# A change to a kernel

A Trainium2 kernel in raw Bass. Each change is traced through the code before it is run; then its result is given, and at the end why.

## The inputs

From the reference program:

~~~python
D_MODEL = 1024
BATCH = 1
SEQ = 256
DEPTH = 2
CHUNK = 64
Q_BLOCK = 128
EPS = 1e-6
MASK_VALUE = -1e30
TINY = 1e-30
H_A = 4
DK_A = D_MODEL // 16
DV_A = 2 * DK_A
ROT_DIM = DK_A // 4
ROPE_THETA = 500000.0
H_B = 4
DK_B = D_MODEL // 16
DV_B = D_MODEL // 16
C_WIDTH = D_MODEL // 4
CONV_WIDTH = 3
D_MIX = H_A * DV_A + H_B * DV_B + C_WIDTH
SPLIT_SIZES = (H_A * 2 * DK_A, H_A * 2 * DK_A, H_A * DV_A,
               H_B * DK_B, H_B * DK_B, H_B * DV_B, H_B * DV_B,
               C_WIDTH, C_WIDTH, C_WIDTH)
D_IN = H_A * (4 * DK_A + DV_A) + H_B * (2 * DK_B + 2 * DV_B) + 3 * C_WIDTH
N_GROUPS = 4
EXPERTS_PER_GROUP = 8
N_EXPERTS = N_GROUPS * EXPERTS_PER_GROUP
TOP_K_INNER = 2
D_EXPERT = D_MODEL // 2
MOE_BLOCK = 256
kernel_name = "hymba_style_hybrid_diffattn_hgrn2_shortconv_hmoe"
_drawn_inputs = setup_inputs
def setup_inputs(seed: int = 0) -> dict:
    key = jax.random.key(seed)
    ks = jax.random.split(key, 24)
    f32 = jnp.float32
    def nrm(k, shape, scale):
        return jax.random.normal(k, shape, f32) * scale
    def gain(k, shape):
        return 1.0 + 0.02 * jax.random.normal(k, shape, f32)
    x = jax.random.normal(ks[0], (BATCH, SEQ, D_MODEL), f32)
    offsets = jax.random.randint(ks[1], (BATCH, 1), 0, 64, dtype=jnp.int32) * CHUNK
    positions = (offsets + jnp.arange(SEQ, dtype=jnp.int32)[None, :]).astype(jnp.int32)
    return {
        "x": x,
        "positions": positions,
        "norm_mix_g": gain(ks[2], (DEPTH, D_MODEL)),
        "w_in": nrm(ks[3], (DEPTH, D_MODEL, D_IN), D_MODEL ** -0.5),
        "attn_q_norm_g": gain(ks[4], (DEPTH, DK_A)),
        "attn_k_norm_g": gain(ks[5], (DEPTH, DK_A)),
        "lambda_q1": nrm(ks[6], (DEPTH, DK_A), 0.1),
        "lambda_k1": nrm(ks[7], (DEPTH, DK_A), 0.1),
        "lambda_q2": nrm(ks[8], (DEPTH, DK_A), 0.1),
        "lambda_k2": nrm(ks[9], (DEPTH, DK_A), 0.1),
        "attn_subln_g": gain(ks[10], (DEPTH, DV_A)),
        "hgrn_lower_bounds": nrm(ks[11], (DEPTH, H_B * DK_B), 0.5),
        "hgrn_norm_g": gain(ks[12], (DEPTH, DV_B)),
        "conv_w": nrm(ks[13], (DEPTH, CONV_WIDTH, C_WIDTH), CONV_WIDTH ** -0.5),
        "w_out": nrm(ks[14], (DEPTH, D_MIX, D_MODEL), D_MIX ** -0.5),
        "norm_ffn_g": gain(ks[15], (DEPTH, D_MODEL)),
        "router_group_w": nrm(ks[16], (DEPTH, D_MODEL, N_GROUPS), D_MODEL ** -0.5),
        "router_group_b": nrm(ks[17], (DEPTH, N_GROUPS), 0.01),
        "router_expert_w": nrm(ks[18], (DEPTH, D_MODEL, N_EXPERTS), D_MODEL ** -0.5),
        "router_expert_b": nrm(ks[19], (DEPTH, N_EXPERTS), 0.01),
        "expert_w_gate": nrm(ks[20], (DEPTH, N_EXPERTS, D_MODEL, D_EXPERT), D_MODEL ** -0.5),
        "expert_w_up": nrm(ks[21], (DEPTH, N_EXPERTS, D_MODEL, D_EXPERT), D_MODEL ** -0.5),
        "expert_w_down": nrm(ks[22], (DEPTH, N_EXPERTS, D_EXPERT, D_MODEL), D_EXPERT ** -0.5),
    }
def setup_inputs(seed=0):
    import zlib
    import numpy as np
    out = dict(_drawn_inputs(seed))
    spreads = {}
    factors = {'attn_k_norm_g': 2.931,
     'hgrn_lower_bounds': 2.819,
     'hgrn_norm_g': 4.457,
     'router_group_b': 14.993,
     'router_expert_b': 10.726,
     'lambda_q2': 3.245,
     'attn_subln_g': 3.07,
     'norm_ffn_g': 3.719}
    for name, (base, spread) in spreads.items():
        noise = np.random.default_rng([zlib.crc32(name.encode()), seed]).standard_normal(out[name].shape)
        drawn = base * np.exp(spread * noise) if base else spread * noise
        out[name] = __import__('jax').numpy.asarray(drawn.astype(out[name].dtype))
    for name, factor in factors.items():
        out[name] = (out[name] * factor).astype(out[name].dtype)
    return out
~~~

## The kernel

This version passes the check below. Parts that the changes do not touch are left out, as marked.

~~~python
import math
from contextlib import ExitStack
import numpy as np
import concourse.bass as bass
from concourse import mybir
F32 = mybir.dt.float32
I32 = mybir.dt.int32
U32 = mybir.dt.uint32
ALU = mybir.AluOpType
ACT = mybir.ActivationFunctionType
AX = mybir.AxisListType.X
ds = bass.ds
P = 128
CONSTS = 45
IDENT_MADE = 13
# ... lines 16 to 24 stand in the diff
        self.sem, self.per, self.credit = sem, per, credit
    def after(self, turn, n):
        return turn * self.per + (n + self.credit)
class Chain:
    def __init__(self, signal, turn):
        self.own, self.turn, self.sem, self.n = signal, turn, signal.sem, 0
    def step(self):
        self.n += 1
        return self.sem
    def last(self):
        return self.own.after(self.turn, self.n)
    def end(self):
        assert self.n == self.own.per, (self.sem, self.n, self.own.per)
def hybrid_trunk(nc, a, out):
    DEPTH, D = a["norm_mix_g"].shape
    SEQ = a["x"].shape[1]
    D_IN = a["w_in"].shape[2]
    TI = SEQ // P
    KT = D // P
    DK = a["attn_q_norm_g"].shape[1]
    DV = a["attn_subln_g"].shape[1]
    HA = 4
    HC = 2 * HA
    HALF = DK // 8
    DB = a["hgrn_norm_g"].shape[1]
    HB = 4
    HP = HB * DB // P
    CW = a["conv_w"].shape[2]
    NG = a["router_group_w"].shape[2]
    NE = a["router_expert_w"].shape[2]
# ... lines 55 to 59 left out
    CAP = 32
    UG = 4
# ... lines 62 to 68 stand in the diff
    LN_CUT = 2.0 ** -60
    assert TI == 2 and KT == 8 and HP == 2 and CW == 2 * P and DE == 4 * P
    ctx = ExitStack()
    with ctx:
        def sb(name, shape, dt=F32):
            return ctx.enter_context(nc.sbuf_tensor(name, shape, dt))
        def sig(name, per, credit=0):
# ... lines 76 to 82 stand in the diff
        before = sb("before", [P, P])
        ones = sb("ones", [P, P])
        iota = sb("iota", [P, P])
# ... lines 86 to 96 left out
        gffn = sb("gffn", [P, DEPTH, KT])
# ... lines 98 to 103 left out
        work = sb("work", [P, 19, 512])
        hg = work[:, 0:6, :]
        u = work[:, 6:19, :]
# ... lines 107 to 117 stand in the diff
        bq, bf, aq, cbT, ccT, cxT = u[:, 0, :], u[:, 1, :], u[:, 2:6, :], u[:, 10, :], u[:, 11, :], u[:, 12, :]
# ... lines 119 to 127 left out
        xg = u[:, 2:4, :].rearrange("p a (k c) -> p (a k) c", c=P)
        ye = u[:, 4:6, :].rearrange("p a n -> p (a n)")
        ye_last = u[:, 10, 0:2 * P]
        sel = u[:, 6, 0:TI * P].rearrange("p (i c) -> p i c", i=TI)
        gat = u[:, 6, TI * P:2 * TI * P].rearrange("p (i c) -> p i c", i=TI)
        gtmp = u[:, 7, 0:TI * P].rearrange("p (i c) -> p i c", i=TI)
        gatT = u[:, 7, TI * P:2 * TI * P]
        gtmp_first = u[:, 8, 0:TI * P].rearrange("p (i c) -> p i c", i=TI)
        spread, spreadT = gtmp, u[:, 7, 0:TI * P]
        gat_both = u[:, 7, :]
# ... lines 138 to 151 left out
        picks = rt[:, 256:256 + TI * NE].rearrange("p (i n) -> p i n", i=TI)
# ... lines 153 to 157 left out
        counts = rt2[:, 416:416 + NE]
# ... lines 159 to 161 left out
        ssq, rstd = col(0, 2), col(4, 2)
# ... lines 163 to 168 left out
        codes, gates = col(128, 4), col(132, 4)
# ... lines 170 to 190 left out
        psum = ctx.enter_context(nc.psum_tensor("psum", [P, 8, 512], F32))
        bank = [psum[:, i, :] for i in range(8)]
# ... lines 193 to 200 left out
        PROJ_BANK = dict(aq0=7, bq=5, bf=6, ak0=7, ak1=6, aq1=4, bi0=6, cc=4, av0=2, cb=0, bi1=2, cx=1, av1=5)
        ROW_OF = dict(aq0=2, aq1=3, ak0=4, ak1=5, av0=6, av1=7, bi0=8, bi1=9, cb=10, cc=11, cx=12)
# ... lines 203 to 205 left out
        SCORE_BANKS = ((5, 3), (3, 5, 6, 7))
# ... lines 207 to 213 stand in the diff
        LAST = [SET_C, SET_B, SET_A, SET_C]
        PLACES = FIRST + SECOND + LATER * (GROUPS - 3) + LAST[0:UG - 1] + [LAST[UG - 1][0:1]]
# ... lines 216 to 220 left out
        def slot(s):
            if s == IN_MAPS:
                return maps[:, :, :].rearrange("p m n -> p (m n)")
# ... lines 224 to 236 stand in the diff
        pos_in, rows_in, out_done = sig("pos_in", 0), sig("rows_in", 0), sig("out_done", 0)
        const_ok = sig("const_ok", CONSTS)
        settled = sig("settled", 0)
        dve_p = sig("dve_p", 0)
# ... lines 241 to 247 stand in the diff
        early_part = [sig(f"early_part{n}", 16) for n in range(3)]
        gate_read = sig("gate_read", 2)
# ... lines 250 to 257 stand in the diff
        z_diff, z_exp, z_ok = sig("z_diff", 8), sig("z_exp", 8), sig("z_ok", 8)
# ... lines 259 to 263 left out
        oa_sq, oa_ok, oat_ps, oat_sb = sig("oa_sq", 2), sig("oa_ok", 2), sig("oat_ps", 2), sig("oat_sb", 2)
# ... lines 265 to 274 left out
        rank_ps, count_ps, routed = sig("rank_ps", 1), sig("count_ps", 1), sig("routed", 1)
        class Experts:
            def __init__(self, t, full):
                self.dve = sig(t + "dve", DVE_G, 1)
                self.gat_ok = sig(t + "gat_ok", 1)
                self.sel_ok, self.gath_ps, self.xg_ok = sig(t + "sel_ok", 1), sig(t + "gath_ps", 2), sig(t + "xg_ok", 2)
# ... lines 281 to 287 stand in the diff
        extra = Experts("x_", xring_full)
        block = ctx.enter_context(nc.Block())
        IN_TURN = [(part, i) for i in range(UG) for part in ("up", "down")]
# ... lines 291 to 296 stand in the diff
        def extra_groups(e, l):
# ... lines 298 to 300 left out
            prior = e.value_load(xinfo[0:1, l:l + 1, 1:2], min_val=0, max_val=DEPTH * MAXX // UG)
# ... lines 302 to 311 left out
        def rows(name):
# ... lines 313 to 317 left out
        def _(e):
# ... lines 319 to 324 left out
            def first_section(l):
# ... lines 326 to 328 left out
                tiles = ring[:, s, 0:KT * width].rearrange("p (k n) -> p k n", k=KT)
# ... lines 330 to 357 left out
            for l in range(DEPTH):
# ... lines 359 to 366 left out
                def half_down(dst, s, ex, half):
                    src = a["expert_w_down"][l:l + 1, ds(ex, 1)].rearrange("l e (p j) n -> p (l e j) n", p=P)
                    e.dma_start(dst, src[:, 2 * half:2 * half + 2, :]).then_inc(ring_full[s].sem, 16)
                def unit(full, S, turn, i, ex, at=LATER, back=2):
                    sg, su, sd = placed(l, at[i])
# ... lines 372 to 376 left out
                first = l * GROUPS
# ... lines 378 to 414 left out
                full = ring_full[IN_ROWS].sem
# ... lines 416 to 418 left out
                e.dma_start(masks[:, :, :].rearrange("p (k m) n -> p k (m n)", k=2), up[:, 5:7, :]).then_inc(full, 16)
# ... lines 420 to 425 stand in the diff
                e.wait_ge(log_ps.sem, log_ps.after(l, 1))
                half_down(hT[:, :, :].rearrange("p (j k) t -> p j (k t)", j=2), IN_HT, 3, 0)
# ... lines 428 to 431 left out
                e.wait_ge(gate_read.sem, gate_read.after(l, 2))
# ... lines 433 to 440 stand in the diff
                e.wait_ge(main.ye_ps.sem, main.ye_ps.after(first, 3))
# ... lines 442 to 444 left out
                e.wait_ge(main.gu_ps.sem, main.gu_ps.after(first + 1, 1))
# ... lines 446 to 448 left out
                e.wait_ge(main.ye_ps.sem, main.ye_ps.after(first + 1, 1))
                part(ring_full, seven[2], 7, 2)
                with e.Fori(2, GROUPS - 1) as g:
                    for i in range(UG):
                        unit(ring_full, main, l * GROUPS + g, i, g * UG + i)
# ... lines 454 to 464 stand in the diff
                    unit(ring_full, main, last, i, (GROUPS - 1) * UG + i, LAST, 3)
                sg, su, sd = placed(l, LAST[UG - 1])
                e.wait_ge(main.gu_ps.sem, main.gu_ps.after(last, UG - 3))
                part(ring_full, sg, NE - 1, 0)
                w_up = a["expert_w_up"][l:l + 1, NE - 1:NE].rearrange("l e (p k) n -> p (l e k n)", k=KT)
                for half in range(2):
                    c = slice(half * SLOT // 2, half * SLOT // 2 + SLOT // 2)
                    e.dma_start(slot(su)[:, c], w_up[:, c]).then_inc(up_half[half].sem, 16)
# ... lines 473 to 482 left out
        def _(e):
# ... lines 484 to 577 left out
        def _(e):
            T = nc.tensor
# ... lines 580 to 586 left out
            def transposed_rows(i, rows):
                for half in range(2):
                    for k in range(4):
                        last = T.transpose(bank[2 * i + half][:, k * P:k * P + P], rows[:, 4 * half + k, :], ident[:, :])
                    last.then_inc(ht_ps.sem, 1)
            def gate_transposes(S, turn, spread_too=False):
# ... lines 593 to 608 stand in the diff
                S = main
# ... lines 610 to 613 left out
                sg, su, sd = slots[i]
                W = [slot(n).rearrange("p (k n) -> p k n", k=KT) for n in (sg, su)]
                def half_up(part, ks):
                    for k in ks:
                        for j in range(4):
                            last = T.matmul(bank[LAST_GU[part]][CAP * j:CAP * j + CAP, 0:P],
                                            xg[:, k, CAP * i:CAP * i + CAP], W[part][:, k, P * j:P * j + P],
                                            start=(k == 0), stop=(k == KT - 1))
# ... lines 622 to 638 stand in the diff
                    if j % 2 == 0:
                        e.wait_ge(down_half[j // 2].sem, down_half[j // 2].after(l, 16))
                    for q in range(4):
# ... lines 642 to 656 stand in the diff
                    expert_units(S, turn, order[0:2], slots, loaded, True)
                    gate_transposes(S, turn)
                    expert_units(S, turn, order[2:], slots, loaded, True)
# ... lines 660 to 662 left out
                e.wait_ge(S.gat_sb.sem, S.gat_sb.after(turn, 1))
                e.wait_ge(S.ye_act.sem, S.ye_act.after(turn, 4))
# ... lines 665 to 672 stand in the diff
                    if part == "up":
# ... lines 674 to 694 left out
                        last.then_inc(S.gu_ps.sem, 1)
                        continue
                    e.wait_ge(S.act_ok.sem, S.act_ok.after(turn, i + 1))
                    if i:
# ... lines 699 to 708 stand in the diff
                                            down[j][:, 2 * P * q:2 * P * q + 2 * P], start=(j == 0), stop=(j == 3))
                    last.then_inc(S.ye_ps.sem, 1)
            for l in range(DEPTH):
# ... lines 712 to 762 left out
                def scores(i):
                    e.wait_ge(qkt_sb.sem, qkt_sb.after(l, 2 * i + 2))
                    n = (i + 1) * P
                    for hd in range(HA):
                        for c in range(2):
                            at, o = (c, hd * n) if i == 0 else (2 * c + hd // 2, hd % 2 * n)
# ... lines 769 to 924 left out
# ... lines 925 to 944 stand in the diff
                    experts(main, l * GROUPS + g, IN_TURN, later, turn_loaded(g))
# ... lines 946 to 952 stand in the diff
        def _(e):
            A = nc.scalar.activation
            def experts(S, turn, order):
# ... lines 956 to 967 stand in the diff
                e.wait_ge(S.ye_ps.sem, S.ye_ps.after(turn, UG))
                A(ye_last[0:P // 2, :], bank[5][0:P // 2, 0:2 * P], ACT.Copy).then_inc(S.ye_act.sem, 1)
            def expert_units(S, turn, order):
                for part, i in order:
                    if part == "up":
                        e.wait_ge(S.gu_ps.sem, S.gu_ps.after(turn, i + 1))
                        A(sil[i % 2], bank[GU_BANK[i % 2]][:, 0:P], ACT.Exp, scale=-1.0).then_inc(S.gu_exp.sem, 1)
# ... lines 975 to 979 left out
            for l in range(DEPTH):
# ... lines 981 to 984 left out
                def copy_out(name):
                    e.wait_ge(proj_ps.sem, proj_ps.after(l, projected(name)))
                    dst, src = u[:, ROW_OF[name], :], bank[PROJ_BANK[name]][:, :]
# ... lines 988 to 1016 left out
                def softmax_exp(i):
# ... lines 1018 to 1021 left out
                    for m in range(HC):
                        at, o = (m // HA, m % HA * n) if i == 0 else (m // 2, m % 2 * n)
                        last = A(sm[:, m, 0:n], bank[SCORE_BANKS[i][at]][:, o:o + n], ACT.Exp, bias=negmax[:, i * HC + m:i * HC + m + 1],
                                 scale=DK ** -0.5, accum_out=denom[:, i * HC + m:i * HC + m + 1])
# ... lines 1026 to 1107 left out
                A(mixT[:, 4:6, :], bank[OBT_BANK][:, :].rearrange("p (c t) -> p c t", c=2), ACT.Copy).then_inc(obt_sb.sem, 1)
                oat_out(1)
# ... lines 1110 to 1117 stand in the diff
                last.then_inc(exp_g.sem, 1)
                e.wait_ge(top_e.sem, top_e.after(l, 1))
                A(edif, edif, ACT.Exp).then_inc(exp_e.sem, 1)
                experts(main, l * GROUPS, OVERLAPPED)
                with e.Fori(1, GROUPS - 1) as g:
                    experts(main, l * GROUPS + g, IN_TURN)
# ... lines 1124 to 1130 stand in the diff
        def _(e):
# ... lines 1132 to 1138 stand in the diff
                e.wait_ge(pro_pe.sem, 1)
# ... lines 1140 to 1145 left out
                TT(lbl, pcol[:, 0:DEPTH * HP].rearrange("p (l h) -> p l h", l=DEPTH), lbm.unsqueeze(1).to_broadcast([P, DEPTH, HP]), ALU.subtract).then_inc(prologue.step(), 1)
# ... lines 1147 to 1161 left out
            def rotations():
# ... lines 1163 to 1186 left out
                TS(turn_n, angc, math.pi, -2 * math.pi, ALU.is_gt, ALU.mult).then_inc(prol.step(), 1)
# ... lines 1188 to 1190 left out
                TS(angc, angc, PI, -PI, ALU.min, ALU.max).then_inc(prologue.step(), 1)
            def experts(S, turn, order, codes, l, chain_turn, meanwhile=None, prepare=None):
                c = Chain(S.dve, chain_turn)
# ... lines 1194 to 1203 stand in the diff
                e.wait_ge(main.dve.sem, main.dve.after(l * (GROUPS - 1) + GROUPS - 2, DVE_G))
                gathered(S, turn, codes, l, c, None, None, True)
                expert_units(S, turn, LAST_TURN, c)
                (gate, up), r = (bank[b][:, 0:P] for b in LAST_GU), silr[i % 2]
                e.wait_ge(S.gu_exp.sem, S.gu_exp.after(turn, UG))
                TS(r, sil[i % 2], 1.0, None, ALU.add).then_inc(c.step(), 1)
# ... lines 1210 to 1213 left out
                e.wait_ge(S.gu_ps.sem, S.gu_ps.after(turn, UG))
                e.wait_ge(c.sem, c.last())
                TT(actv[i % 2], up, r, ALU.mult).then_inc(c.step(), 1)
# ... lines 1217 to 1248 stand in the diff
                if spread_too:
                    TT(gat, gat, other, ALU.add).then_inc(c.step(), 1)
# ... lines 1251 to 1255 left out
                else:
                    TT(gat, gat, other, ALU.add).then_inc(S.gat_ok.sem, 1)
# ... lines 1258 to 1264 stand in the diff
            def expert_units(S, turn, order, c):
                for part, i in order:
                    if part == "up":
                        gu, r = bank[GU_BANK[i % 2]], silr[i % 2]
                        e.wait_ge(S.gu_exp.sem, S.gu_exp.after(turn, i + 1))
                        TS(r, sil[i % 2], 1.0, None, ALU.add).then_inc(c.step(), 1)
# ... lines 1271 to 1280 left out
                    e.wait_ge(S.ye_ps.sem, S.ye_ps.after(turn, i + 1))
                    for q in range(2, 4):
                        last = V.tensor_copy(ye[CAP * i:CAP * i + CAP, 2 * P * q:2 * P * q + 2 * P], bank[5][CAP * q:CAP * q + CAP, 0:2 * P])
# ... lines 1284 to 1290 stand in the diff
                    if plus:
                        STT(v, sums, 1.0 / n, plus[0], ALU.mult, ALU.add).then_inc(c.step(), 1)
                        STT(vh, sums, -0.5 / n, plus[1], ALU.mult, ALU.add).then_inc(c.step(), 1)
                    else:
                        TS(v, sums, 1.0 / n, EPS, ALU.mult, ALU.add).then_inc(c.step(), 1)
                        TS(vh, sums, -0.5 / n, -0.5 * EPS, ALU.mult, ALU.add).then_inc(c.step(), 1)
                    if other:
# ... lines 1298 to 1304 stand in the diff
                        if m == 1:
                            STT(w, dst, vh, dst, ALU.mult, ALU.mult).then_inc(c.step(), 1)
                        else:
                            TT(w, dst, dst, ALU.mult).then_inc(c.step(), 1)
# ... lines 1309 to 1321 stand in the diff
                    TT(hT[:, 4 * half:4 * half + 4, i * P:i * P + P], bank[n % 4][:, :].rearrange("p (k c) -> p k c", k=4),
                       gain[:, l, 4 * half:4 * half + 4].unsqueeze(2).to_broadcast([P, 4, P]), ALU.mult).then_inc(ht_sb.sem, 1)
# ... lines 1324 to 1340 left out
                def residual(i):
                    for half in range(2):
                        e.wait_ge(op_ps.sem, op_ps.after(l, 2 * i + half + 1))
                        xs = x[:, i, half * 512:half * 512 + 512]
# ... lines 1345 to 1413 left out
                def scaled(n):
# ... lines 1415 to 1422 left out
                    for hh in range(2):
                        rows = slice(64 * hh, 64 * hh + 64)
# ... lines 1425 to 1576 left out
                for i in range(TI):
# ... lines 1578 to 1585 stand in the diff
                V.memset(lg[:, :, NE + NG:NE + 8], -3.0e38).then_inc(c.step(), 1)
                for i in range(TI):
                    STT(lg[:, i, 0:NE + NG], logits[:, i, 0:NE + NG], rstd[:, i:i + 1], rb[:, l, :], ALU.mult, ALU.add).then_inc(c.step(), 1)
# ... lines 1589 to 1630 left out
                def gate_values():
                    e.wait_ge(exp_g.sem, exp_g.after(l, 1))
                    e.wait_ge(exp_e.sem, exp_e.after(l, 1))
                    TS(gates[:, TI:2 * TI], edif, 1.0, None, ALU.add).then_inc(c.step(), 1)
# ... lines 1635 to 1637 left out
                    V.reciprocal(gates[:, 0:TI], gates[:, TI:2 * TI]).then_inc(c.step(), 1)
# ... lines 1639 to 1645 stand in the diff
                    e.wait_ge(c.sem, c.last())
                    TT(over, counts.unsqueeze(2).to_broadcast([P, NE, SEQ // CAP - 1]),
                       thr_cap.unsqueeze(1).to_broadcast([P, NE, SEQ // CAP - 1]), ALU.is_gt).then_inc(c.step(), 1)
# ... lines 1649 to 1651 left out
                    V.tensor_tensor_scan(out=upto, data0=ones[:, 0:NE], data1=units, initial=0.0, op0=ALU.mult, op1=ALU.add).then_inc(c.step(), 1)
# ... lines 1653 to 1681 left out
                count, prior = extra_groups(e, l)
# ... lines 1683 to 1706 left out
~~~

## The check

Each version is built for the chip and then run in the instruction-level simulator with its race detector on. The run must end, and the outputs must be finite and agree with the reference within bounds. A version can fail by a data race, a semaphore race, a deadlock, NaN or inf, wrong values, a read of memory that it has not written, or a refusal by the build. The simulator fills memory that was never written with NaN and refuses most reads of bytes that still belong to an earlier tile.

## Change 1, to the kernel above

~~~diff
--- before.py
+++ after.py
@@ -16,9 +16,9 @@
 MASKS = 23
 ONES_MADE = 3
 WARM_UP = 8
-DVE_M = 217
-DVE_G = 24
-DVE_LAST = 26
+DVE_M = 219
+DVE_G = 25
+DVE_LAST = 27
 POOL_M = 2
 class Signal:
     def __init__(self, sem, per, credit=0):
@@ -62,7 +62,7 @@
     GROUPS = NE // UG
     MAXX = SEQ * NK // CAP
     R = 6
-    AHEAD, XTRA, IN_MAPS, IN_WORK, IN_HT, IN_ROWS = R, R + 1, R + 2, R + 3, R + 4, R + 5
+    AHEAD, XTRA, IN_MAPS, IN_WORK, IN_HT, IN_ROWS, ASIDE = R, R + 1, R + 2, R + 3, R + 4, R + 5, R + 6
     ROW_LOADS = 5
     SLOT = 4096
     NO_SLOT = 65536.0
@@ -76,7 +76,7 @@
             return Signal(ctx.enter_context(nc.semaphore(name)), per, credit)
         ring = sb("ring", [P, R + 2, SLOT])
         x = sb("x", [P, TI, D])
-        h = sb("h", [P, TI, KT, P])
+        aside = sb("aside", [P, TI, KT, P])
         hT = sb("hT", [P, KT, SEQ])
         mixT = hT
         ident = sb("ident", [P, P])
@@ -107,11 +107,11 @@
         maps = sb("maps", [P, 2 * HC, SEQ])
         qkT = maps[:, 0:HC, :]
         sm = maps[:, HC:2 * HC, :]
-        sT = h[:, 0, :, :].rearrange("p (a m) t -> p a m t", a=2)
-        far = h[:, 1, 0:2 * HP, :].rearrange("p (a m) t -> p a m t", a=2)
+        sT = aside[:, 0, :, :].rearrange("p (a m) t -> p a m t", a=2)
+        far = aside[:, 1, 0:2 * HP, :].rearrange("p (a m) t -> p a m t", a=2)
         apart = [u[:, n, :].rearrange("p (m a t) -> p m a t", a=2, t=P // 2) for n in range(2)]
         G_, Q_, KEY_, D_, Z0_ = 0, 1, 2, 3, 4
-        oa_junk = h[:, 1, 4:8, :]
+        oa_junk = aside[:, 1, 4:8, :]
         ob_junk = hg[:, Z0_ + 1, :].rearrange("p (m d) -> p m d", d=DB)
         x_junk = u[:, 2:4, :].rearrange("p a n -> p (a n)")
         wT = maps[:, 0:6, :].rearrange("p m (a k) -> p (m a) k", k=P)
@@ -207,7 +207,7 @@
         WT_BANK, PV_BANK, OB_BANK = (1, 3, 0), (4, 5), 7
         OAT_BANK, OBT_BANK = (1, 4), 6
         SET_A, SET_B, SET_C = (3, 4, 5), (0, 1, 2), (AHEAD, XTRA, IN_WORK)
-        FIRST = [(3, IN_ROWS, 5), (2, AHEAD, IN_MAPS), (0, 1, IN_WORK), (4, XTRA, IN_MAPS)]
+        FIRST = [(3, IN_ROWS, 5), (2, AHEAD, IN_MAPS), (0, 1, IN_WORK), (4, XTRA, ASIDE)]
         SECOND = [(2, 3, 5), SET_C, SET_B, SET_A]
         SECOND_ODD = [(3, 2, 5)] + SECOND[1:]
         LATER = [SET_B, SET_A, SET_B, SET_A]
@@ -224,13 +224,15 @@
             if s == IN_WORK:
                 return work[:, 0:8, :].rearrange("p m n -> p (m n)")
             return ring[:, s, :]
-        def down_tiles(s, half_in_ht=False):
+        def down_tiles(s):
+            if s == ASIDE:
+                early = hT[:, :, :].rearrange("p (j k) t -> p j (k t)", j=2)
+                return [early[:, j, :] for j in range(2)] + [aside[:, j, :, :].rearrange("p k c -> p (k c)") for j in range(2)]
             tiles = slot(s).rearrange("p (j n) -> p j n", j=4)
-            early = hT[:, :, :].rearrange("p (j k) t -> p j (k t)", j=2)
-            return [(early if half_in_ht and j < 2 else tiles)[:, j, :] for j in range(4)]
+            return [tiles[:, j, :] for j in range(4)]
         def loads(s, i):
-            if s in (IN_HT, IN_ROWS):
-                return 1 if s == IN_HT else ROW_LOADS
+            if s in (IN_HT, IN_ROWS, ASIDE):
+                return ROW_LOADS if s == IN_ROWS else 1
             before = sum(s == at for _, _, at in SECTIONS) + sum(s == at for at in WOUT)
             return before + sum(s in PLACES[at] for at in range(i + 1))
         x_in = [sig(f"x_in{i}", 0) for i in range(TI)]
@@ -241,7 +243,7 @@
         pro_dve, pro_act, pro_pe = sig("pro_dve", 3), sig("pro_act", 0), sig("pro_pe", 0)
         gain_in, params_in, router_in = sig("gain_in", 0), sig("params_in", 0), sig("router_in", 0)
         ring_full = [sig(f"ring_full{s}", 16 * loads(s, NE - 1))
-                     for s in range(R + 6)]
+                     for s in range(R + 7)]
         masks_again = sig("masks_again", MASKS)
         up_half = [sig(f"up_half{n}", 16) for n in range(2)]
         down_half = [sig(f"down_half{n}", 16) for n in range(2)]
@@ -250,8 +252,7 @@
         gate_ps, tail_ps, tail_added = sig("gate_ps", 1), sig("tail_ps", TI), sig("tail_added", TI)
         xring_full = [sig(f"xring_full{i}", 32) for i in range(R)]
         dve_m = sig("dve_m", DVE_M)
-        sums_ok, h_ok, ht_ps, ht_sb = sig("sums_ok", 4), sig("h_ok", 2), sig("ht_ps", 8), sig("ht_sb", 8)
-        rstd_mixed = sig("rstd_mixed", 2)
+        sums_ok, ht_ps, ht_sb = sig("sums_ok", 4), sig("ht_ps", 8), sig("ht_sb", 8)
         rstd_ok, row_ps, row_sb = sig("rstd_ok", 1), sig("row_ps", 1), sig("row_sb", 1)
         proj_ps, cols_sb, proj_sb = sig("proj_ps", 13), sig("cols_sb", 2), sig("proj_sb", 11)
         hg_dve, hg_act, hg_qk = sig("hg_dve", 2), sig("hg_act", 3), sig("hg_qk", 1)
@@ -281,7 +282,7 @@
                 self.gat_ps, self.gat_sb = sig(t + "gat_ps", 1), sig(t + "gat_sb", 1)
                 self.gu_ps, self.gu_exp, self.act_ok = sig(t + "gu_ps", 4, 2), sig(t + "gu_exp", 4), sig(t + "act_ok", 4)
                 self.ye_ps, self.ye_act, self.ye_dve = sig(t + "ye_ps", 4, 2), sig(t + "ye_act", 4), sig(t + "ye_dve", 4)
-                self.scat_ps, self.x_added = sig(t + "scat_ps", 4), sig(t + "x_added", 4, 1)
+                self.scat_ps = sig(t + "scat_ps", 4)
                 self.full = full
         main = Experts("m_", ring_full)
         last_dve = sig("last_dve", DVE_LAST)
@@ -291,6 +292,7 @@
         OVERLAPPED = [("up", 0), ("up", 1), ("down", 0), ("up", 2), ("down", 1), ("up", 3), ("down", 2), ("down", 3)]
         LAST_TURN = [("up", 0), ("up", 1), ("down", 0), ("up", 2), ("down", 1), ("down", 2)]
         GU_BANK = (4, 6)
+        SUM_BANK = (0, 1, 2, 3)
         LAST_GU = (6, 7)
         def settle(e):
             e.sem_inc(settled.sem, 1)
@@ -420,6 +422,8 @@
                 e.dma_start(up_rows[7], up[:, 7, :]).then_inc(full, 16)
                 e.wait_ge(oat_ps.sem, oat_ps.after(l, 2))
                 e.dma_start(u[:, 4:6, :], up[:, 0:2, :]).then_inc(full, 16)
+                e.wait_ge(oa_sq.sem, oa_sq.after(l, 2))
+                half_down(aside[:, :, :, :].rearrange("p j k c -> p j (k c)"), ASIDE, 3, 1)
                 e.wait_ge(op_ps.sem, op_ps.after(l, 4))
                 part(ring_full, place(l, FIRST[2][0]), 2, 0)
                 part(ring_full, place(l, FIRST[2][1]), 2, 1)
@@ -433,8 +437,7 @@
                 part(ring_full, place(l, FIRST[1][0]), 4, 1 - four.index(gate_slot))
                 e.wait_ge(main.ye_ps.sem, main.ye_ps.after(first, 1))
                 part(ring_full, four[2], 4, 2)
-                e.wait_ge(main.ye_ps.sem, main.ye_ps.after(first, 2))
-                half_down(slot(IN_MAPS).rearrange("p (j n) -> p j n", j=4)[:, 2:4, :], IN_MAPS, 3, 1)
+                e.wait_ge(main.gu_ps.sem, main.gu_ps.after(first, 2))
                 part(ring_full, five[0], 5, 0)
                 e.wait_ge(main.gu_ps.sem, main.gu_ps.after(first, 4))
                 part(ring_full, five[1], 5, 1)
@@ -454,11 +457,11 @@
                 count, prior = extra_groups(e, l)
                 with e.If(count > 0):
                     with e.Fori(0, count) as t:
-                        e.wait_ge(main.x_added.sem, main.x_added.after(l * GROUPS + GROUPS - 1, 0))
+                        e.wait_ge(main.scat_ps.sem, main.scat_ps.after(l * GROUPS + GROUPS - 1, 0))
                         for i in range(UG):
                             ex = e.value_load(xinfo[0:1, l:l + 1, ds(t * UG + (2 + i), 1)], min_val=0, max_val=NE - 1)
                             unit(xring_full, extra, prior + t, i, ex)
-                        e.wait_ge(extra.x_added.sem, extra.x_added.after(prior + t, 4))
+                        e.wait_ge(extra.scat_ps.sem, extra.scat_ps.after(prior + t, 4))
                         settle(e)
                 last = l * GROUPS + GROUPS - 1
                 for i in range(UG - 1):
@@ -593,16 +596,17 @@
                 e.wait_ge(S.gat_ok.sem, S.gat_ok.after(turn, 1))
                 if spread_too:
                     for i in range(TI):
-                        T.transpose(bank[2][:, i * P:i * P + P], spread[:, i, :], ident[:, :])
+                        T.transpose(bank[7][:, i * P:i * P + P], spread[:, i, :], ident[:, :])
                 for i in range(TI):
-                    last = T.transpose(bank[2][:, (TI + i) * P:(TI + i) * P + P], gat[:, i, :], ident[:, :])
+                    last = T.transpose(bank[7][:, (TI + i) * P:(TI + i) * P + P], gat[:, i, :], ident[:, :])
                 last.then_inc(S.gat_ps.sem, 1)
             def gathered(S, turn):
                 e.wait_ge(S.sel_ok.sem, S.sel_ok.after(turn, 1))
                 for half in range(2):
                     for k in range(4):
                         for i in range(TI):
-                            last = T.matmul(bank[half][:, k * P:k * P + P], h[:, i, 4 * half + k, :], sel[:, i, :],
+                            rows = x[:, i, :].rearrange("p (c k) -> p k c", k=KT)
+                            last = T.matmul(bank[GU_BANK[half]][:, k * P:k * P + P], rows[:, 4 * half + k, :], sel[:, i, :],
                                             start=(i == 0), stop=(i == TI - 1))
                     last.then_inc(S.gath_ps.sem, 1)
             def last_experts(l, turn, slots, loaded):
@@ -622,17 +626,17 @@
                     return last
                 e.wait_ge(ring_full[sg].sem, loaded(sg, i))
                 half_up(0, range(KT)).then_inc(gate_ps.sem, 1)
+                e.wait_ge(S.gat_sb.sem, S.gat_sb.after(turn, 1))
                 e.wait_ge(up_half[0].sem, up_half[0].after(l, 16))
                 half_up(1, range(0, 4))
                 e.wait_ge(up_half[1].sem, up_half[1].after(l, 16))
                 half_up(1, range(4, KT)).then_inc(S.gu_ps.sem, 1)
-                e.wait_ge(S.gat_sb.sem, S.gat_sb.after(turn, 1))
                 e.wait_ge(S.ye_act.sem, S.ye_act.after(turn, UG - 1))
                 e.wait_ge(S.ye_dve.sem, S.ye_dve.after(turn, UG - 1))
                 early = CAP * (UG - 1)
                 for n in range(4):
-                    T.matmul(bank[n][:, :], gatT[0:early, n // 2 * P:n // 2 * P + P], ye[0:early, n % 2 * 512:n % 2 * 512 + 512],
-                             start=True, stop=True).then_inc(S.scat_ps.sem, 1)
+                    T.matmul(bank[SUM_BANK[n]][:, :], gatT[0:early, n // 2 * P:n // 2 * P + P], ye[0:early, n % 2 * 512:n % 2 * 512 + 512],
+                             start=False, stop=False).then_inc(S.scat_ps.sem, 1)
                 e.wait_ge(S.act_ok.sem, S.act_ok.after(turn, UG))
                 down = down_tiles(sd)
                 for j in range(4):
@@ -642,15 +646,18 @@
                         last = T.matmul(bank[5][CAP * q:CAP * q + CAP, 0:2 * P], actT[i % 2][:, CAP * j:CAP * j + CAP],
                                         down[j][:, 2 * P * q:2 * P * q + 2 * P], start=(j == 0), stop=(j == 3))
                 last.then_inc(S.ye_ps.sem, 1)
-                e.wait_ge(S.x_added.sem, S.x_added.after(turn, 4))
                 e.wait_ge(S.ye_act.sem, S.ye_act.after(turn, UG))
                 e.wait_ge(S.ye_dve.sem, S.ye_dve.after(turn, UG))
-                for t in range(TI):
-                    for q in range(4):
-                        rows = slice(CAP * q, CAP * q + CAP)
-                        last = T.matmul(bank[4 * t + q][:, 0:2 * P], spreadT[rows, t * P:t * P + P], ye_last[rows, :],
-                                        start=True, stop=True)
-                    last.then_inc(tail_ps.sem, 1)
+                def tail(t, q, final=False):
+                    rows, half = slice(CAP * q, CAP * q + CAP), q % 2
+                    return T.matmul(bank[SUM_BANK[2 * t + q // 2]][:, 2 * P * half:2 * P * half + 2 * P], spreadT[rows, t * P:t * P + P],
+                                    ye_last[rows, :], start=False, stop=final)
+                for t, q in ((0, 0), (0, 2), (1, 1), (1, 3)):
+                    tail(t, q)
+                tail(0, 1, True)
+                tail(0, 3, True).then_inc(tail_ps.sem, 1)
+                tail(1, 0, True)
+                tail(1, 2, True).then_inc(tail_ps.sem, 1)
             def experts(S, turn, order, slots, loaded):
                 gathered(S, turn)
                 if order is OVERLAPPED:
@@ -665,8 +672,8 @@
                 e.wait_ge(S.ye_dve.sem, S.ye_dve.after(turn, 4))
                 for n in range(4):
                     i, half = n // 2, n % 2
-                    T.matmul(bank[(6, 7, 0, 1)[n]][:, :], gatT[:, i * P:i * P + P], ye[:, half * 512:half * 512 + 512],
-                             start=True, stop=True).then_inc(S.scat_ps.sem, 1)
+                    T.matmul(bank[SUM_BANK[n]][:, :], gatT[:, i * P:i * P + P], ye[:, half * 512:half * 512 + 512],
+                             start=(order is OVERLAPPED), stop=False).then_inc(S.scat_ps.sem, 1)
             def expert_units(S, turn, order, slots, loaded, first_group=False):
                 for part, i in order:
                     sg, su, sd = slots[i]
@@ -699,10 +706,9 @@
                         e.wait_ge(S.ye_act.sem, S.ye_act.after(turn, i))
                         e.wait_ge(S.ye_dve.sem, S.ye_dve.after(turn, i))
                     e.wait_ge(S.full[sd].sem, loaded(sd, i))
-                    early = first_group and i == UG - 1
-                    if early:
+                    if sd == ASIDE:
                         e.wait_ge(S.full[IN_HT].sem, loaded(IN_HT, i))
-                    down = down_tiles(sd, early)
+                    down = down_tiles(sd)
                     for j in range(4):
                         for q in range(4):
                             last = T.matmul(bank[5][CAP * q:CAP * q + CAP, 0:2 * P], actT[i % 2][:, CAP * j:CAP * j + CAP],
@@ -925,20 +931,19 @@
                 router_logits(1)
                 def keep_warm(turns):
                     for n in range(turns):
-                        T.matmul(bank[7][:, :], ident[:, :], x[:, 0, 0:512], start=True, stop=True)
+                        T.matmul(bank[0][:, :], ident[:, :], x[:, 0, 0:512], start=True, stop=True)
                 keep_warm(4)
                 e.wait_ge(picks_ok.sem, picks_ok.after(l, 1))
                 T.matmul(bank[5][:, 0:TI * NE], before[:, :], picks[:, :, :], start=True, stop=False)
                 T.matmul(bank[5][:, NE:2 * NE], ones[:, :], picks[:, 0, :], start=False, stop=True).then_inc(rank_ps.sem, 1)
-                T.matmul(bank[6][:, 0:NE], ones[:, :], picks[:, 0, :], start=True, stop=False)
-                T.matmul(bank[6][:, 0:NE], ones[:, :], picks[:, 1, :], start=False, stop=True).then_inc(count_ps.sem, 1)
+                T.matmul(bank[7][:, 0:NE], ones[:, :], picks[:, 0, :], start=True, stop=False)
+                T.matmul(bank[7][:, 0:NE], ones[:, :], picks[:, 1, :], start=False, stop=True).then_inc(count_ps.sem, 1)
                 keep_warm(2)
                 first, second, later, final = ([placed(l, slots) for slots in group] for group in (FIRST, SECOND_ODD if l % 2 else SECOND, LATER, LAST))
                 def unit_loaded(g):
                     return lambda s, i: ring_full[s].after(l, 16 * loads(place(l, s), g * UG + i))
                 def turn_loaded(g):
                     return lambda s, i: ring_full[s].after(l, 16 * (loads(place(l, s), 2 * UG - 1) + i // 2 - 3)) + g * 32
-                e.wait_ge(h_ok.sem, h_ok.after(l, 2))
                 experts(main, l * GROUPS, OVERLAPPED, first, unit_loaded(0))
                 experts(main, l * GROUPS + 1, IN_TURN, second, unit_loaded(1))
                 with e.Fori(2, GROUPS - 1) as g:
@@ -946,7 +951,7 @@
                 count, prior = extra_groups(e, l)
                 with e.If(count > 0):
                     with e.Fori(0, count) as t:
-                        e.wait_ge(main.x_added.sem, main.x_added.after(l * GROUPS + GROUPS - 1, 0))
+                        e.wait_ge(main.scat_ps.sem, main.scat_ps.after(l * GROUPS + GROUPS - 1, 0))
                         experts(extra, prior + t, IN_TURN, later, lambda s, i: xring_full[s].after(prior + t, 16 * (i // 2 + 1)))
                 last_experts(l, l * GROUPS + GROUPS - 1, final, unit_loaded(GROUPS - 1))
         @block.scalar
@@ -956,12 +961,12 @@
                 ahead = 2 if order is OVERLAPPED else 0
                 expert_units(S, turn, order[0:ahead])
                 e.wait_ge(S.gat_ps.sem, S.gat_ps.after(turn, 1))
-                A(gatT, bank[2][:, TI * P:2 * TI * P], ACT.Copy).then_inc(S.gat_sb.sem, 1)
+                A(gatT, bank[7][:, TI * P:2 * TI * P], ACT.Copy).then_inc(S.gat_sb.sem, 1)
                 expert_units(S, turn, order[ahead:])
             def last_experts(l, turn):
                 S, i = main, UG - 1
                 e.wait_ge(S.gat_ps.sem, S.gat_ps.after(turn, 1))
-                A(gat_both, bank[2][:, :], ACT.Copy).then_inc(S.gat_sb.sem, 1)
+                A(gat_both, bank[7][:, :], ACT.Copy).then_inc(S.gat_sb.sem, 1)
                 expert_units(S, turn, LAST_TURN)
                 e.wait_ge(gate_ps.sem, gate_ps.after(l, 1))
                 A(sil[i % 2], bank[LAST_GU[0]][:, 0:P], ACT.Exp, scale=-1.0).then_inc(S.gu_exp.sem, 1)
@@ -1110,8 +1115,6 @@
                 for i in range(TI):
                     e.wait_ge(x_mixed.sem, x_mixed.after(l, 2 * i + 2))
                     row_squares(TI + i, i)
-                    e.wait_ge(rstd_mixed.sem, rstd_mixed.after(l, i + 1))
-                    A(h[:, i, :, :], x[:, i, :].rearrange("p (c k) -> p k c", k=KT), ACT.Copy, scale=rstd[:, i:i + 1]).then_inc(h_ok.sem, 1)
                 e.wait_ge(top_g.sem, top_g.after(l, 1))
                 for i in range(TI):
                     last = A(rjunk[:, i, :], lg[:, i, NE:NE + NG], ACT.Exp, bias=nmg[:, i:i + 1], accum_out=expsum[:, i:i + 1])
@@ -1124,7 +1127,7 @@
                 count, prior = extra_groups(e, l)
                 with e.If(count > 0):
                     with e.Fori(0, count) as t:
-                        e.wait_ge(main.x_added.sem, main.x_added.after(l * GROUPS + GROUPS - 1, 0))
+                        e.wait_ge(main.scat_ps.sem, main.scat_ps.after(l * GROUPS + GROUPS - 1, 0))
                         experts(extra, prior + t, IN_TURN)
                 last_experts(l, l * GROUPS + GROUPS - 1)
         @block.vector
@@ -1132,7 +1135,6 @@
             V = nc.vector
             TT, TS, STT = V.tensor_tensor, V.tensor_scalar, V.scalar_tensor_tensor
             for S in (main, extra):
-                e.sem_inc(S.x_added.sem, 1)
                 e.sem_inc(S.dve.sem, 1)
             prologue, prol = Chain(pro_dve, 0), Chain(dve_p, 0)
             def lower_bounds():
@@ -1194,10 +1196,6 @@
                 e.wait_ge(c.sem, c.last())
                 gathered(S, turn, codes, l, c, meanwhile, prepare)
                 expert_units(S, turn, order, c)
-                for n in range(4):
-                    e.wait_ge(S.scat_ps.sem, S.scat_ps.after(turn, n + 1))
-                    xs = x[:, n // 2, n % 2 * 512:n % 2 * 512 + 512]
-                    TT(xs, bank[(6, 7, 0, 1)[n]][:, :], xs, ALU.add).then_inc(S.x_added.sem, 1)
                 c.end()
             def last_experts(l, turn):
                 S, i, c = main, UG - 1, Chain(last_dve, l)
@@ -1217,32 +1215,26 @@
                 e.wait_ge(c.sem, c.last())
                 V.transpose(actT[i % 2].rearrange("p (j c) -> p j c", j=4),
                             actv[i % 2].rearrange("p (r j) -> p j r", j=4)).then_inc(S.act_ok.sem, 1)
-                for n in range(4):
-                    e.wait_ge(S.scat_ps.sem, S.scat_ps.after(turn, n + 1))
-                    xs = x[:, n // 2, n % 2 * 512:n % 2 * 512 + 512]
-                    TT(xs, bank[n][:, :], xs, ALU.add).then_inc(S.x_added.sem, 1)
                 e.wait_ge(S.ye_ps.sem, S.ye_ps.after(turn, UG))
                 V.tensor_copy(ye_last[P // 2:P, :], bank[5][P // 2:P, 0:2 * P]).then_inc(S.ye_dve.sem, 1)
-                e.wait_ge(S.x_added.sem, S.x_added.after(turn, 4))
                 for t in range(TI):
                     e.wait_ge(tail_ps.sem, tail_ps.after(l, t + 1))
-                    xs = x[:, t, :].rearrange("p (q n) -> p q n", q=4)
-                    TT(xs, psum[:, 4 * t:4 * t + 4, 0:2 * P], xs, ALU.add).then_inc(tail_added.sem, 1)
+                    xs = x[:, t, :].rearrange("p (q n) -> p q n", q=2)
+                    TT(xs, psum[:, SUM_BANK[2 * t]:SUM_BANK[2 * t] + 2, :], xs, ALU.add).then_inc(tail_added.sem, 1)
                 c.end()
             def gathered(S, turn, codes, l, c, meanwhile=None, prepare=None, spread_too=False):
+                other = gtmp_first if prepare else gtmp
                 for i in range(TI):
-                    TS(sel[:, i, :], iota[:, :], codes[:, i:i + 1], None, ALU.is_equal).then_inc(c.step(), 1)
-                e.wait_ge(c.sem, c.last())
+                    TS(sel[:, i, :], iota[:, :], codes[:, i:i + 1], rstd[:, i:i + 1], ALU.is_equal, ALU.mult).then_inc(c.step(), 1)
                 for i in range(TI):
-                    last = STT(sel[:, i, :], iota[:, :], codes[:, TI + i:TI + i + 1], sel[:, i, :], ALU.is_equal, ALU.add)
-                    if i < TI - 1:
-                        last.then_inc(c.step(), 1)
-                last.then_inc(S.sel_ok.sem, 1)
+                    TS(other[:, i, :], iota[:, :], codes[:, TI + i:TI + i + 1], rstd[:, i:i + 1], ALU.is_equal, ALU.mult).then_inc(c.step(), 1)
+                e.wait_ge(c.sem, c.last())
+                TT(sel, sel, other, ALU.add).then_inc(S.sel_ok.sem, 1)
+                e.wait_ge(S.sel_ok.sem, S.sel_ok.after(turn, 1))
                 if prepare:
                     prepare()
                 for i in range(TI):
                     TS(gat[:, i, :], iota[:, :], codes[:, i:i + 1], gates[:, i:i + 1], ALU.is_equal, ALU.mult).then_inc(c.step(), 1)
-                other = gtmp_first if prepare else gtmp
                 for i in range(TI):
                     TS(other[:, i, :], iota[:, :], codes[:, TI + i:TI + i + 1], gates[:, TI + i:TI + i + 1], ALU.is_equal, ALU.mult).then_inc(c.step(), 1)
                 e.wait_ge(c.sem, c.last())
@@ -1258,7 +1250,7 @@
                 TS(codes, codes, -float(UG * CAP), None, ALU.add).then_inc(c.step(), 1)
                 for half in range(2):
                     e.wait_ge(S.gath_ps.sem, S.gath_ps.after(turn, half + 1))
-                    TT(xg[:, 4 * half:4 * half + 4, :], bank[half][:, :].rearrange("p (k c) -> p k c", k=4),
+                    TT(xg[:, 4 * half:4 * half + 4, :], bank[GU_BANK[half]][:, :].rearrange("p (k c) -> p k c", k=4),
                        gffn[:, l, 4 * half:4 * half + 4].unsqueeze(2).to_broadcast([P, 4, P]), ALU.mult).then_inc(S.xg_ok.sem, 1)
                 if meanwhile:
                     meanwhile()
@@ -1284,7 +1276,7 @@
                     last.then_inc(S.ye_dve.sem, 1)
             for l in range(DEPTH):
                 c = Chain(dve_m, l)
-                def rsqrt(dst, sums, n, between=(), plus=None, done=None):
+                def rsqrt(dst, sums, n, between=(), plus=None):
                     other = list(between)
                     m = sums.shape[1]
                     v, vh, w = rs_v[:, 0:m], rs_h[:, 0:m], rs_w[:, 0:m]
@@ -1298,7 +1290,7 @@
                         other.pop(0)()
                     e.wait_ge(c.sem, c.last())
                     TS(dst.bitcast(I32), v.bitcast(I32), -0.5, float(0x5F3759DF), ALU.mult, ALU.add).then_inc(c.step(), 1)
-                    for at in range(3):
+                    for _ in range(3):
                         if other:
                             other.pop(0)()
                         e.wait_ge(c.sem, c.last())
@@ -1309,13 +1301,8 @@
                             e.wait_ge(c.sem, c.last())
                             TT(w, w, vh, ALU.mult).then_inc(c.step(), 1)
                         e.wait_ge(c.sem, c.last())
-                        last = STT(dst, w, 1.5, dst, ALU.add, ALU.mult)
-                        if at == 2 and done:
-                            last.then_inc(done.sem, 1)
-                        else:
-                            last.then_inc(c.step(), 1)
-                    if not done:
-                        e.wait_ge(c.sem, c.last())
+                        STT(dst, w, 1.5, dst, ALU.add, ALU.mult).then_inc(c.step(), 1)
+                    e.wait_ge(c.sem, c.last())
                 def take_transposed(n, gain):
                     i, half = n % 4 // 2, n % 2
                     e.wait_ge(ht_ps.sem, ht_ps.after(l, n + 1))
@@ -1578,8 +1565,7 @@
                     residual(i)
                     e.wait_ge(sums_ok.sem, sums_ok.after(l, 2 + i + 1))
                     rsqrt(rstd[:, i:i + 1], ssq[:, i:i + 1], D,
-                          [lambda n=4 + 2 * i + half: take_transposed(n, gffn) for half in range(2)], done=rstd_mixed)
-                    e.wait_ge(rstd_mixed.sem, rstd_mixed.after(l, i + 1))
+                          [lambda n=4 + 2 * i + half: take_transposed(n, gffn) for half in range(2)])
                 e.wait_ge(router_in.sem, 16 * (1 + 4 * DEPTH))
                 e.wait_ge(log_ps.sem, log_ps.after(l, 1))
                 logits = bank[4][:, 0:TI * 64].rearrange("p (i n) -> p i n", i=TI)
@@ -1639,7 +1625,7 @@
                     e.wait_ge(c.sem, c.last())
                     TT(gates[:, TI:2 * TI], gates[:, 0:TI], edif, ALU.mult).then_inc(c.step(), 1)
                     e.wait_ge(count_ps.sem, count_ps.after(l, 1))
-                    V.tensor_copy(counts, bank[6][:, 0:NE]).then_inc(c.step(), 1)
+                    V.tensor_copy(counts, bank[7][:, 0:NE]).then_inc(c.step(), 1)
                     e.wait_ge(c.sem, c.last())
                 def extra_units():
                     TS(full4, rank4, float(CAP), NO_SLOT, ALU.is_lt, ALU.mult).then_inc(c.step(), 1)
~~~

### Trace

1. Hunks in order.
- DVE_M 217→219, DVE_G 24→25, DVE_LAST 26→27.
- New slot number ASIDE = 12. Buffer `h` becomes `aside`, still [P, 2, 8, 128], holding `sT`, `far`, `oa_junk`.
- FIRST[3] down moves from IN_MAPS to ASIDE; `down_tiles`, `loads` and the ring_full count (R+7) follow.
- `h_ok`, `rstd_mixed`, `x_added` go. SUM_BANK = (0,1,2,3).
- DMA queue: aside load after `oa_sq`; `gu_ps` 2 replaces `ye_ps` 2; extra groups wait on `scat_ps`.
- PE: gate transposes in bank 7; gather from `x` into banks 4, 6; scatter accumulates in banks 0-3; tail reordered; keep_warm in bank 0; counts in bank 7.
- ACT: gatT from bank 7; no scaled copy of x.
- DVE: `sel` carries rstd; x additions only at the end; rsqrt loses `done`.

2. Chain counts. Old `gathered`: two TS steps plus one STT step, the second STT going to sel_ok: 3. New: four TS steps, TT going to sel_ok: 4. That is +1, so 25 and 27 match. In `rsqrt` the third-round STT used `done` for the two mixed calls; both now step: 217 + 2 = 219. The final `e.wait_ge(c.sem, c.last())` is now unconditional, so rstd is complete before its later use.

3. Does `sel` give the same values? Old: h = x·rstd, gathered with 0/1. New: x gathered with rstd at each code's column. A token has two codes; the two masks are added. Contraction runs over tokens, on the partitions, where rstd also lies. xg is then multiplied by gffn as before. x is not altered until the tail additions, so every group gathers the same x. Two pointer scalars (`codes`, `rstd`) are used in one TS just as `codes`, `gates` are. Values agree.

4. Is `other` reused too early? TT reads sel and other and increments sel_ok; DVE then executes `e.wait_ge(S.sel_ok.sem, S.sel_ok.after(turn, 1))` before writing other for the gates. At the start of a turn from group 2 on, gtmp's last reader is the previous turn's gat addition, after which later chain steps were waited for. In the last turn the wait on `main.dve` precedes `gathered`. gatT is columns 256:512 of row 7, gtmp is 0:256; disjoint. In the first group other is row 8, now written before `prepare`; its last hidden readers belong to the mixer and are not printed.

5. Is x ready without h_ok? PE waits sel_ok, issued by DVE after its residual additions to x. sel_ok therefore covers x. `rows` is a stride-8 view with 128 columns, within one partition row; fp32 matmul operand in SBUF is legal.

6. Bank occupancy in a group. Gather writes 4 and 6; the previous turn's gate/up values in 4 and 6 are read by ACT (gu_exp) and then by DVE, which does both before the next sel_ok. Up of unit 0 overwrites bank 4 only once xg is there, since xg is its operand and xg_ok follows the bank read. Logits in bank 4 are read by DVE before picks and codes, hence before sel_ok. Rank in bank 5 likewise precedes codes.

7. Bank 7: the counts matmul, then the first group's gate transposes. `V.tensor_copy(counts, bank[7][:, 0:NE])` ends `gate_values`, which also produces `gates`; gat needs them, and gate transposes wait for gat_ok. So the copy precedes the transposes. In the last group `half_up(1)` writes bank 7; ACT's gat_both read of it is closed by the moved wait on gat_sb. ACT performs that copy before its units, on gat_ps alone, so the move creates no cycle.

8. keep_warm now writes bank 0 with start. Bank 0 held the transposes of n = 4, read by DVE in `take_transposed`, whose ht_sb increment follows the read. Router logits need hT and precede keep_warm on PE. The second keep_warm is before the group-0 scatter, so it destroys no sum.

9. Accumulation. Group 0: `start=(order is OVERLAPPED)` is True for four full-bank writes, one per bank 0..3, setting all 512 columns. Groups 1 to 6, extra groups, and the early matmul of group 7 use start=False and add. No printed group instruction uses start in banks 0-3 in between: 4, 6 and 7 take gather, units and transposes, 5 takes ye. Layer 1 begins with start again. The Trainium skill states that start clears bits over the bank and quadrants written, so four single full-bank starts are safe.

10. Tail row tiles. The Trainium skill (PSUM) warns that different row tiles may not write one bank at the same time. Order: (0,0) bank 0 row 0; (0,2) bank 1 row 2; (1,1) bank 2 row 1; (1,3) bank 3 row 3; then (0,1) bank 0 row 1. Could (0,1) overlap (0,0)? Row tile 1 is still held by (1,1), issued after (0,0) with equal length, and matmuls start and end in program order. So (0,0) leaves the array first. (0,3) on row 3 follows (1,3), later than its bank partner (0,2). (1,0) and (1,2) start after (0,1) and (0,3), which waited for (1,1) and (1,3). No overlap of partners beyond drain edges follows.

11. Tail columns: q = 1 goes to bank 2t, columns 256:512; q = 2 to bank 2t+1, columns 0:256, which equals D columns 512:768. DVE reads two banks as [P, 2, 512] against x as [P, 2, 512]. tail_ps is incremented on (0,3) and (1,2): two per layer. While DVE reads banks 0, 1, PE writes 2, 3. The stop flag is absent on the half of each bank that is written first; the skill says it has no effect, and rank's first columns are likewise never stopped.

12. Dropped x_added waits. `main.scat_ps.after(l*8+7, 0)` is 28 for l = 0: seven turns of four. Extra: `after(prior + t, 4)`. scat_ps has no credit and no stray increment. ye and gatT are overwritten only after ye_ps / gat_ps of the next turn, which PE issues after the scatter, and matmuls complete in order.

13. ASIDE load. ring_full has 13 entries, index 12; one DMA of 16 per layer, `loads` is 1. PE waits on ASIDE and on IN_HT; tiles 0, 1 come from hT, 2, 3 from aside. IN_MAPS loses one load and one PLACES entry together. Is aside free? `oa_sq` 2 covers oa_junk; `oat_ps` 2, waited before it, follows earlier PE work. Whether all `sT` and `far` readers precede it on PE lies in left-out lines; ACT taking the obt copy before `oat_out(1)` points that way.

14. `gu_ps` 2 before five[0]: SECOND[1] is SET_C, so five[0] is AHEAD, the up slot of unit 1, whose matmul is done at gu_ps 2. The credit of 2 is in `after`. XTRA waits gu_ps 4, IN_WORK ye_ps 3. Sound.

15. Forecast: no printed line fails. The riskiest access is the DMA into `aside` while the mixer's scratch may live; the printed waits `oat_ps.after(l, 2)` and `oa_sq.after(l, 2)` close it as far as visible. The tail's shared banks come next and are closed by the chosen order. A pass is expected, with a data race as the remaining risk.

Verdict before the run: it passes the check (chance of passing: 77 in 100).

### Result

The version failed with a data race.

~~~text
PsumBankConflict: PSUM bank conflict (core 0): PE WRITE(psum) and the earlier PE WRITE(psum) both use PSUM bank 0, partitions 0-31, and nothing orders them: the earlier instruction is PE instruction #2176 and engine PE is only synchronized with PE instructions through #2175. PSUM collision: two Tensor Engine matmuls from different row tiles (stationary operands at SBUF partitions 0 and 32, tiling mode 32x128) write the same PSUM bank quadrant (partitions 0-127 and 0-127) without ordering. The PE array runs different row tiles of one tiling mode concurrently; on trn2 this is NRT error 1004 (PSUM_COLLISION) at 4 or more fp32 columns per matmul and silently wrong sums at 1-2 columns.
Prior Instruction I-2675 :  PE Matmult wait:S[m_ye_dve]>=32 out=[dt.float32@psum_set:[[4096, 128], [1, 256]]] in=[dt.float32@work_set+8192:[[9728, 32], [1, 256]], dt.float32@work_set+6656:[[9728, 32], [1, 128]]] start_tensor_calc=False stop_tensor_calc=False tile_size=(32, 128) tile_position=(0, 0) 
Current Instruction I-2679 :  PE Matmult out=[dt.float32@psum_set+256:[[4096, 128], [1, 256]]] in=[dt.float32@work_set+319488:[[9728, 32], [1, 256]], dt.float32@work_set+317952:[[9728, 32], [1, 128]]] start_tensor_calc=False stop_tensor_calc=True tile_size=(32, 128) tile_position=(32, 0) 
~~~

## Trying a fix

The current instruction, a Matmult at tile_position (32, 0) writing psum_set+256, is `tail(0, 1, True)`. The prior one, at (0, 0) and waiting on m_ye_dve, is `tail(0, 0)`, PE #2176. Both write bank 0, but PE is synchronized only through #2175. `SUM_BANK[2 * t + q // 2]` puts q = 0, 1 into one bank and q = 2, 3 into the next; the old `bank[4 * t + q]` gave each row tile its own bank. Step 10 saw this hazard and took the issue order as its cure, but that order completes nothing before the partner starts. (0, 3), (1, 0) and (1, 2) likewise meet (0, 2), (1, 1) and (1, 3) in banks 1, 2 and 3. The repair is to supply a completion wait. The first four use four different banks, so one increment on (1, 3) and one wait before (0, 1) cover all pairs and keep the sums in SUM_BANK.

~~~diff
--- before.py
+++ after.py
@@ -251,4 +251,5 @@
         gate_read = sig("gate_read", 2)
         gate_ps, tail_ps, tail_added = sig("gate_ps", 1), sig("tail_ps", TI), sig("tail_added", TI)
+        tail_half = sig("tail_half", 1)
         xring_full = [sig(f"xring_full{i}", 32) for i in range(R)]
         dve_m = sig("dve_m", DVE_M)
@@ -654,5 +655,7 @@
                                     ye_last[rows, :], start=False, stop=final)
                 for t, q in ((0, 0), (0, 2), (1, 1), (1, 3)):
-                    tail(t, q)
+                    last = tail(t, q)
+                last.then_inc(tail_half.sem, 1)
+                e.wait_ge(tail_half.sem, tail_half.after(l, 1))
                 tail(0, 1, True)
                 tail(0, 3, True).then_inc(tail_ps.sem, 1)
~~~

Matmuls complete in program order, so the increment on (1, 3) also covers (0, 0), (0, 2) and (1, 1). PE waits for it before any second write to banks 0 to 3, and the last four again use four different banks. tail_half rises once per layer, matching `after(l, 1)`, on the engine that waits. The change removed more semaphores than it and this patch add. The main risk is a later fault that this one hid, in the final sums or in layer 1. Chance of passing: 85 in 100.

The patched version passed the check.

The run confirms that the wait satisfies the check in both layers; the patched version was not run on a chip. The patch cures the fault and keeps the accumulated sums. It gives up overlap between the first four tail matmuls and the last four, since (0, 1) needs only (0, 0) but waits through (1, 3). "completes nothing before the partner starts" overstates: issue order merely does not guarantee that the first write is complete. No printed line shows another such place.

## Why change 1 failed

The deciding rule is in the message and on the Trainium skill's PSUM page: different row tiles may not write one bank at the same time, and software must order them. Disjoint columns do not help. Before the change, `bank[4 * t + q]` kept the row tiles apart. The page reports a collision error for row tiles that do collide; whether three intervening matmuls leave a collision on a chip was not run.

The trace in hindsight. Step 10 went wrong. It cited the warning, then closed it with "Row tile 1 is still held by (1,1)" and "No overlap of partners beyond drain edges follows". In-order starts and ends do not show that one matmul's writes finish before the next begins; the Trainium skill gives about 4 ns between starts on different row tiles and says the drain of one matmul overlaps the fill of the next. The step itself left "drain edges" open.

The printed tail has its last waits, on `ye_act` and `ye_dve`, before all eight matmuls. Comparing the removed bank index with the new one would have shown what kept the row tiles apart.

Step 15 repeated the error, calling the tail's shared banks "closed by the chosen order", and ranked the `aside` load above this place. The patched version leaves that load untouched and passes, which settles the simulator only.

To carry over. Issue order, intervening matmuls and disjoint columns are neither.
